# A change to a kernel

A Trainium2 kernel in Tile. Each change is traced through the code before it is run; then its result is given, and at the end why.

## The inputs

From the reference program:

~~~python
D_MODEL = 1024
BATCH = 1
SEQ = 512
DEPTH = 1
CHUNK = 64
POOL_WINDOWS = (2, 4, 8, 16)
N_POOL_GROUPS = len(POOL_WINDOWS)
POOL_WIDTH = D_MODEL // 2
POOL_GROUP_DIM = POOL_WIDTH // N_POOL_GROUPS
SSM_HEAD_DIM = 64
SSM_WIDTH = 3 * D_MODEL // 2
SSM_HEADS = SSM_WIDTH // SSM_HEAD_DIM
SSM_GROUPS = 4
SSM_STATE = 128
CONV_WIDTH = 4
MIX_WIDTH = POOL_WIDTH + SSM_WIDTH
CONV_CHANNELS = SSM_WIDTH + 2 * SSM_GROUPS * SSM_STATE
IN_PROJ_WIDTH = POOL_WIDTH + SSM_WIDTH + CONV_CHANNELS + SSM_HEADS
D_FF = 2816
FFN_RES_WEIGHT = 0.5
N_SUBLAYERS = 3
NORM_EPS = 1e-5
kernel_name = "hybrid_pool_ssd_macaron_adaln_block"
_first_inputs = setup_inputs
~~~

The reference program's inputs, by name, type and shape:

~~~text
x: float32 [1, 512, 1024]
c: float32 [1, 1024]
w_ada: float32 [1, 1024, 9216]
b_ada: float32 [1, 9216]
norm_g: float32 [1, 3, 1024]
ffn1_in: float32 [1, 1024, 5632]
ffn1_out: float32 [1, 2816, 1024]
w_in: float32 [1, 1024, 4632]
w_pool: float32 [1, 4, 128, 128]
pool_scale: float32 [1, 512]
conv_w: float32 [1, 4, 2560]
conv_b: float32 [1, 2560]
dt_bias: float32 [1, 24]
a_log: float32 [1, 24]
d_skip: float32 [1, 24]
ssm_norm_g: float32 [1, 1536]
w_out: float32 [1, 2048, 1024]
ffn2_in: float32 [1, 1024, 5632]
ffn2_out: float32 [1, 2816, 1024]
final_g: float32 [1024]
~~~

## The kernel

This version passes the check below.

~~~python
from contextlib import ExitStack
import numpy as np
import concourse.bass as bass
import concourse.tile as tile
from concourse import mybir
F32 = mybir.dt.float32
F32R = mybir.dt.float32r
I32 = mybir.dt.int32
AF = mybir.ActivationFunctionType
ALU = mybir.AluOpType
PSUM = bass.MemoryType.PSUM
P = 128
NT = 512
HT = 256
KD = 8
NPAIR = 22
PORTIONS = ((0, 8), (8, 16), (16, 22))
NHEAD = 24
NG = 4
NCHK = 4
EPS = 1e-5
NSTART = 3
RING = 6
RAW = 3
NBIG = 44
NTMP = 8
FULL = (0, NT)
HALVES = ((0, HT), (HT, NT))
C_C = 0
C_BADA = 8
C_NG = C_BADA + 72
C_FG = C_NG + 24
C_CW = C_FG + 8
C_CB = C_CW + 80
C_PS = C_CB + 20
C_SG = C_PS + 4
C_DS = C_SG + 12
C_DTB = C_DS + 12
C_AL = C_DTB + NHEAD
C_ID = C_AL + NHEAD
NVEC = C_ID + P
K_TRI = 0
K_MASK = 128
K_CNT = 640
K_SEL = 656
NCONST = K_SEL + NHEAD
class Weights:
    def __init__(self, nc, pool, units):
        self.nc, self.pool, self.units = nc, pool, units
        self.tiles = []
        self.used = 0
    def ensure(self, upto):
        nc = self.nc
        while len(self.tiles) < min(upto, len(self.units)):
            _, ap, n = self.units[len(self.tiles)]
            raw = self.pool.tile([P, 1024], F32, name="w_raw", tag="w_raw", bufs=RAW)
            lo = self.pool.tile([P, 1024], F32R, name="w_lo", tag="w_lo", bufs=RING)
            hi = self.pool.tile([P, 1024], F32R, name="w_hi", tag="w_hi", bufs=RING)
            nc.sync.dma_start(out=raw[:, :n], in_=ap)
            nc.scalar.copy(out=hi[:, :n], in_=raw[:, :n])
            nc.vector.tensor_tensor(out=lo[:, :n], in0=raw[:, :n], in1=hi[:, :n].bitcast(F32), op=ALU.subtract)
            self.tiles.append((hi, lo))
    def take(self, keys, ahead=RING):
        i = self.used
        self.ensure(max(i + len(keys), i + ahead))
        for j, key in enumerate(keys):
            assert self.units[i + j][0] == key, (self.units[i + j][0], key)
        self.used = i + len(keys)
        out = self.tiles[i:i + len(keys)]
        for j in range(i, i + len(keys)):
            self.tiles[j] = None
        return out
class Block:
    def __init__(self, ctx, tc, a):
        self.tc, self.nc, self.a = tc, tc.nc, a
        self.sb = ctx.enter_context(tc.tile_pool(name="sb", bufs=1))
        self.ps = ctx.enter_context(tc.tile_pool(name="ps", bufs=1, space=PSUM))
        self.W = Weights(self.nc, self.sb, self.plan())
        self.pending = None
    def big(self, dt=F32):
        return self.sb.tile([P, NT], dt, name="big", tag="big", bufs=NBIG)
    def tmp(self, dt=F32):
        return self.sb.tile([P, NT], dt, name="tmp", tag="tmp", bufs=NTMP)
    def bank(self, tag="mm"):
        return self.ps.tile([P, NT], F32, name="ps_" + tag, tag=tag, bufs={"mm": 4, "t": 2, "y": 2}[tag])
    def plan(self):
        a = self.a
        u = [(("s", k), a["w1s"][k], NSTART * 256) for k in range(KD)]
        def ffn(f, first):
            for pi, (p0, p1) in enumerate(PORTIONS):
                for j in range(max(p0, first), p1):
                    for ab in range(2):
                        u.append((("in", f, j, ab), a["ffn%d_in" % f][2 * j + ab], 1024))
                for m in range(KD):
                    u.append((("out", f, pi, m), a["ffn%d_out" % f][m, :, p0 * P:p1 * P], (p1 - p0) * P))
        def mix(t):
            u.append((("mix", t), a["w_in"][t], 1024))
        ffn(1, NSTART)
        for t in range(4):
            mix(t)
        u.append((("dt",), a["w_dt"], KD * NHEAD))
        for step in self.mixer_steps():
            if step[0] in ("conv", "z"):
                for t in self.mix_tiles(*step):
                    mix(t)
            elif step[0] == "out":
                k0, k1 = step[1], step[2]
                for m in range(KD):
                    u.append((("mo", k0, m), a["w_out"][m, :, k0 * P:k1 * P], (k1 - k0) * P))
        ffn(2, 0)
        return u
    @staticmethod
    def mixer_steps():
        return (("conv", 0), ("z", 0), ("ssd", 0), ("conv", 1), ("z", 1), ("out", 0, 7), ("ssd", 1),
                ("conv", 2), ("z", 2), ("ssd", 2), ("conv", 3), ("z", 3), ("ssd", 3), ("out", 7, 13), ("out", 13, 16))
    @staticmethod
    def mix_tiles(kind, g):
        if kind == "z":
            return [4 + 3 * g + i for i in range(3)]
        return [28 + g, 32 + g] + [16 + 3 * g + i for i in range(3)]
    def mm3(self, ps, w, wc, act, sl, first, last, mcols=P):
        hi, lo = w
        ahi, alo = act
        n = sl[1] - sl[0]
        s = slice(*sl)
        c = slice(wc * mcols, (wc + 1) * mcols)
        o = ps[0:mcols, 0:n]
        T = self.nc.tensor
        T.matmul(o, lhsT=hi[:, c], rhs=ahi[:, s], start=first, stop=False)
        T.matmul(o, lhsT=hi[:, c], rhs=alo[:, s], start=False, stop=False)
        T.matmul(o, lhsT=lo[:, c], rhs=ahi[:, s], start=False, stop=last)
    def split(self, src, hi, lo, sl=FULL):
        s = slice(*sl)
        n = sl[1] - sl[0]
        self.nc.scalar.copy(out=hi[:, s], in_=src[:, :n])
        self.nc.vector.tensor_tensor(out=lo[:, s], in0=src[:, :n], in1=hi[:, s].bitcast(F32), op=ALU.subtract)
    def inv_root(self, v, y, t, u):
        V = self.nc.vector
        V.tensor_scalar(out=y.bitcast(I32), in0=v.bitcast(I32), scalar1=-0.5, scalar2=float(0x5F3759DF),
                        op0=ALU.mult, op1=ALU.add)
        V.tensor_tensor(out=t, in0=y, in1=y, op=ALU.mult)
        V.tensor_tensor(out=t, in0=t, in1=v, op=ALU.mult)
        V.tensor_scalar(out=u, in0=t, scalar1=0.375, scalar2=-1.25, op0=ALU.mult, op1=ALU.add)
        V.tensor_tensor(out=u, in0=u, in1=t, op=ALU.mult)
        V.scalar_tensor_tensor(out=y, in0=u, scalar=1.875, in1=y, op0=ALU.add, op1=ALU.mult)
        V.tensor_tensor(out=t, in0=y, in1=y, op=ALU.mult)
        V.scalar_tensor_tensor(out=t, in0=t, scalar=-0.5, in1=v, op0=ALU.mult, op1=ALU.mult)
        V.scalar_tensor_tensor(out=y, in0=t, scalar=1.5, in1=y, op0=ALU.add, op1=ALU.mult)
    def rstd(self, acc, sl, count):
        nc = self.nc
        n = sl[1] - sl[0]
        ps = self.bank("t")
        nc.tensor.matmul(ps[:, :n], lhsT=self.ones, rhs=acc[:, sl[0]:sl[1]], start=True, stop=True)
        v, y, t, u = (self.tmp()[:, :n] for _ in range(4))
        nc.vector.tensor_scalar(out=v, in0=ps[:, :n], scalar1=1.0 / count, scalar2=EPS, op0=ALU.mult, op1=ALU.add)
        self.inv_root(v, y, t, u)
        return y
    def rstd_first(self, accs):
        nc = self.nc
        ps = self.bank("t")
        for c in range(NCHK):
            for i, acc in enumerate(accs):
                nc.tensor.matmul(ps[:, 2 * c:2 * c + 2], lhsT=acc[:, c * P:(c + 1) * P], rhs=self.ones[:, 0:2],
                                 start=i == 0, stop=i == len(accs) - 1)
        v, y, t, u = (self.sb.tile([P, 2 * NCHK], F32, name="root%d" % i) for i in range(4))
        nc.vector.tensor_scalar(out=v, in0=ps[:, 0:2 * NCHK], scalar1=1.0 / (KD * P), scalar2=EPS,
                                op0=ALU.mult, op1=ALU.add)
        self.inv_root(v, y, t, u)
        pb = self.bank("y")
        for c in range(NCHK):
            d = self.tmp()
            nc.vector.tensor_scalar(out=d[:, 0:P], in0=self.ident, scalar1=y[:, 2 * c:2 * c + 1], scalar2=None,
                                    op0=ALU.mult)
            nc.tensor.matmul(pb[:, c * P:(c + 1) * P], lhsT=self.ones, rhs=d[:, 0:P], start=True, stop=True)
        rs = self.big()
        nc.scalar.copy(out=rs, in_=pb)
        return rs
    def square_into(self, src, sl, acc, first):
        s = slice(*sl)
        if first:
            self.nc.scalar.activation(out=acc[:, s], in_=src, func=AF.Square)
            return
        q = self.tmp()[:, :sl[1] - sl[0]]
        self.nc.scalar.activation(out=q, in_=src, func=AF.Square)
        self.nc.vector.tensor_tensor(out=acc[:, s], in0=acc[:, s], in1=q, op=ALU.add)
    def ada_load(self, k):
        ws = []
        for q in range(4):
            w = self.big()
            self.nc.sync.dma_start(out=w, in_=self.a["ada0"][k, q])
            ws.append(w)
        self.W.ensure(k + 1)
        return ws
    def ada_first(self, k, ws):
        nc = self.nc
        pa = self.bank("t")
        for d in range(KD):
            o = 32 * (d % 4)
            nc.tensor.matmul(pa[o:o + 32, 0:HT], lhsT=self.sc32[:, d, :],
                             rhs=ws[d // 2][:, (d % 2) * HT:(d % 2 + 1) * HT], start=d < 4, stop=d >= 4)
        row = self.tmp()
        nc.scalar.copy(out=row[:, :HT], in_=pa[:, :HT])
        return row
    def ada_turn(self, k, row):
        nc = self.nc
        pt = self.bank("t")
        for j in range(2):
            nc.tensor.transpose(out=pt[:, j * P:(j + 1) * P], in_=row[:, j * P:(j + 1) * P], identity=self.ident)
        nc.vector.tensor_reduce(out=self.mod[:, 0:2, k],
                                in_=pt[:, :HT].rearrange("p (j q r) -> p j q r", j=2, r=32)[:, :, :, 0],
                                axis=mybir.AxisListType.X, op=ALU.add)
        nc.vector.tensor_tensor(out=self.mod[:, 0:2, k], in0=self.mod[:, 0:2, k], in1=self.bada[:, 0:2, k], op=ALU.add)
        nc.vector.scalar_tensor_tensor(out=self.gs[:, 0, k:k + 1], in0=self.mod[:, 1, k:k + 1], scalar=1.0,
                                       in1=self.ng[:, 0, k:k + 1], op0=ALU.add, op1=ALU.mult)
    def ada_rest(self):
        nc, V = self.nc, self.nc.vector
        for j in (2, 4, 3, 5, 7, 6, 8):
            row = None
            for h in range(2):
                acc = self.big()
                for q in range(KD):
                    w = self.big()
                    nc.sync.dma_start(out=w, in_=self.a["ada"][j - 2, h, q])
                    s = self.sc[:, q:q + 1]
                    if q == 0:
                        V.tensor_scalar(out=acc, in0=w, scalar1=s, scalar2=None, op0=ALU.mult)
                    else:
                        V.scalar_tensor_tensor(out=acc, in0=w, scalar=s, in1=acc, op0=ALU.mult, op1=ALU.add)
                    if q < KD - 1:
                        yield
                ps = self.bank("t")
                for i in range(4):
                    nc.tensor.matmul(ps[32 * i:32 * (i + 1), 0:P], lhsT=self.ones[:, 0:32],
                                     rhs=acc[:, i * P:(i + 1) * P], start=True, stop=True)
                row = self.tmp()
                nc.scalar.copy(out=row[:, 0:P], in_=ps[:, 0:P])
                for i in range(4):
                    o = 64 * h + 16 * i
                    nc.gpsimd.dma_start(out=self.mod[o:o + 16, j, :],
                                        in_=row[32 * i:32 * i + 1, 0:P].rearrange("o (p k) -> o p k", k=KD))
                if h == 0:
                    yield
            m = self.mod[:, j, :]
            V.tensor_tensor(out=m, in0=m, in1=self.bada[:, j, :], op=ALU.add)
            sub, typ = divmod(j, 3)
            if typ == 1:
                V.scalar_tensor_tensor(out=self.gs[:, sub, :], in0=m, scalar=1.0, in1=self.ng[:, sub, :],
                                       op0=ALU.add, op1=ALU.mult)
            elif typ == 2 and sub != 1:
                V.tensor_scalar(out=m, in0=m, scalar1=0.5, scalar2=None, op0=ALU.mult)
            yield
    def pump(self, n):
        for _ in range(n):
            next(self.bg, None)
    def modulate(self, sub, k, sl, rs, h, t=None):
        nc = self.nc
        n = sl[1] - sl[0]
        if t is None:
            t = self.tmp()[:, :n]
            nc.vector.tensor_tensor(out=t, in0=self.x[:, k, sl[0]:sl[1]], in1=rs, op=ALU.mult)
        h32 = self.tmp()[:, :n]
        nc.scalar.activation(out=h32, in_=t, func=AF.Identity, scale=self.gs[:, sub, k:k + 1],
                             bias=self.mod[:, 3 * sub, k:k + 1])
        self.split(h32, h[k][0], h[k][1], sl)
    def new_h(self):
        return [(self.big(F32R), self.big(F32R)) for _ in range(KD)]
    def norm_h(self, sub, halves=HALVES):
        h = self.new_h()
        with self.tc.high_priority():
            for sl in halves:
                rs = self.rstd(self.sacc, sl, KD * P)
                for k in range(KD):
                    self.modulate(sub, k, sl, rs, h)
        return h
    def add_out(self, ps, m, sl, gate, stats):
        n = sl[1] - sl[0]
        xs = self.x[:, m, sl[0]:sl[1]]
        self.nc.vector.scalar_tensor_tensor(out=xs, in0=ps[:, :n], scalar=self.mod[:, gate, m:m + 1], in1=xs,
                                            op0=ALU.mult, op1=ALU.add)
        if stats:
            self.square_into(xs, sl, self.sacc, m == 0)
    def out_proj(self, keys, acts, gate, last, late):
        nk = len(acts)
        full = KD - late if last else KD
        for m in range(full):
            (w,) = self.W.take(keys[m:m + 1])
            ps = self.bank()
            for k in range(nk):
                self.mm3(ps, w, k, acts[k], FULL, k == 0, k == nk - 1)
            self.add_out(ps, m, FULL, gate, last)
            self.pump(3)
        if full == KD:
            return
        ws = self.W.take(keys[full:])
        for sl in HALVES:
            for m in range(full, KD):
                ps = self.bank()
                for k in range(nk):
                    self.mm3(ps, ws[m - full], k, acts[k], sl, k == 0, k == nk - 1)
                self.add_out(ps, m, sl, gate, True)
    def glu(self, pa, pb, sl, g):
        nc = self.nc
        n = sl[1] - sl[0]
        sa = self.tmp()[:, :n]
        nc.scalar.activation(out=sa, in_=pa[:, :n], func=AF.Silu)
        g32 = self.tmp()[:, :n]
        nc.vector.tensor_tensor(out=g32, in0=sa, in1=pb[:, :n], op=ALU.mult)
        self.split(g32, g[0], g[1], sl)
    def new_act(self):
        return self.big(F32R), self.big(F32R)
    def pair(self, f, j, h, g):
        wa, wb = self.W.take([("in", f, j, 0), ("in", f, j, 1)])
        pa, pb = self.bank(), self.bank()
        for ps, w in ((pa, wa), (pb, wb)):
            for k in range(KD):
                self.mm3(ps, w, k, h[k], FULL, k == 0, k == KD - 1)
        self.glu(pa, pb, FULL, g)
    def pairs_by_halves(self, f, js, h, gs):
        ws = self.W.take([("in", f, j, ab) for j in js for ab in range(2)])
        for sl in HALVES:
            pss = [self.bank() for _ in ws]
            for k in range(KD):
                for ps, w in zip(pss, ws):
                    self.mm3(ps, w, k, h[k], sl, k == 0, k == KD - 1)
            for i, g in enumerate(gs):
                self.glu(pss[2 * i], pss[2 * i + 1], sl, g)
    def ffn(self, f, h, gate, first, pumps):
        for pi, (p0, p1) in enumerate(PORTIONS):
            gs = {j: self.new_act() for j in range(p0, p1)} if pi else self.g0
            j = p0 if pi else first
            while j < p1:
                if f == 2 and j == 0:
                    self.pairs_by_halves(f, (0, 1), h, (gs[0], gs[1]))
                    j = 2
                    continue
                self.pair(f, j, h, gs[j])
                self.pump(pumps + (pi == 0))
                j += 1
            last = pi == len(PORTIONS) - 1
            self.out_proj([("out", f, pi, m) for m in range(KD)], [gs[j] for j in range(p0, p1)], gate, last, 4)
    def start(self):
        nc, sb, a = self.nc, self.sb, self.a
        V, S = nc.vector, nc.scalar
        vec = sb.tile([P, NVEC], F32, name="vec")
        cst = sb.tile([P, NCONST], F32, name="cst")
        self.wpool = sb.tile([P, NT], F32, name="wpool")
        self.x = sb.tile([P, KD, NT], F32, name="x")
        for k in range(KD):
            nc.sync.dma_start(out=self.x[:, k, :], in_=a["x"][:, k, :])
            if k == 2:
                nc.sync.dma_start(out=vec, in_=a["vec"])
        self.cst = cst
        self.vec = vec
        self.bada = vec[:, C_BADA:C_BADA + 72].rearrange("p (j k) -> p j k", k=KD)
        self.ng = vec[:, C_NG:C_NG + 24].rearrange("p (j k) -> p j k", k=KD)
        self.ident = vec[:, C_ID:C_ID + P]
        self.tri = cst[:, K_TRI:K_TRI + P]
        ones = sb.tile([P, P], F32, name="ones")
        V.memset(ones, 1.0)
        self.ones = ones
        self.sc = sb.tile([P, KD], F32, name="sc")
        S.activation(out=self.sc, in_=vec[:, C_C:C_C + KD], func=AF.Silu)
        self.sc32 = sb.tile([P, KD, 32], F32, name="sc32")
        V.tensor_copy(out=self.sc32, in_=self.sc.broadcast_to([P, KD, 32]))
        self.mod = sb.tile([P, 9, KD], F32, name="mod")
        self.gs = sb.tile([P, 3, KD], F32, name="gs")
        self.sacc = sb.tile([P, NT], F32, name="sacc")
        warm = self.bank("y")
        for i in range(20):
            nc.tensor.matmul(warm[:, 0:P], lhsT=ones, rhs=ones, start=True, stop=True)
        accs = [self.sacc] + [self.big() for _ in range(2)]
        for k in range(KD):
            self.square_into(self.x[:, k, :], FULL, accs[max(0, k - 5)], k == 0 or k > 5)
        with self.tc.high_priority():
            rs = self.rstd_first(accs)
        h = self.new_h()
        pss = [self.bank() for _ in range(4)] + [self.bank("y") for _ in range(2)]
        rows, ts = {}, {}
        def load(k):
            if k < KD:
                rows[k] = self.ada_first(k, self.ada_load(k))
            else:
                self.W.ensure(k + 1)
        def scaled(k):
            ts[k] = self.tmp()
            V.tensor_tensor(out=ts[k], in0=self.x[:, k, :], in1=rs, op=ALU.mult)
        load(0)
        scaled(0)
        load(1)
        self.ada_turn(0, rows[0])
        self.modulate(0, 0, FULL, rs, h, ts[0])
        scaled(1)
        load(2)
        self.ada_turn(1, rows[1])
        self.modulate(0, 1, FULL, rs, h, ts[1])
        for k in range(KD):
            (w,) = self.W.take([("s", k)], ahead=1)
            for i in range(2 * NSTART):
                self.mm3(pss[i], w, i, h[k], FULL, k == 0, k == KD - 1)
                if i == 2 and k + 2 < KD:
                    scaled(k + 2)
                    self.ada_turn(k + 2, rows[k + 2])
                    self.modulate(0, k + 2, FULL, rs, h, ts[k + 2])
            load(k + 3)
        self.g0 = {j: self.new_act() for j in range(*PORTIONS[0])}
        for j in range(NSTART):
            self.glu(pss[2 * j], pss[2 * j + 1], FULL, self.g0[j])
        nc.sync.dma_start(out=cst, in_=a["cst"])
        nc.sync.dma_start(out=self.wpool, in_=a["w_pool"])
        self.bg = self.ada_rest()
        return h
    def mix_tile(self, t, h):
        (w,) = self.W.take([("mix", t)])
        ps = self.bank()
        for k in range(KD):
            self.mm3(ps, w, k, h[k], FULL, k == 0, k == KD - 1)
        return ps
    def pool_in(self, h):
        nc = self.nc
        ws = self.W.take([("mix", t) for t in range(4)])
        us = [self.big() for _ in range(4)]
        for sl in HALVES:
            pss = [self.bank() for _ in ws]
            for k in range(KD):
                for ps, w in zip(pss, ws):
                    self.mm3(ps, w, k, h[k], sl, k == 0, k == KD - 1)
            for ps, u in zip(pss, us):
                nc.scalar.copy(out=u[:, sl[0]:sl[1]], in_=ps[:, :HT])
        return us
    def pool_mix(self, us, acts):
        nc, V = self.nc, self.nc.vector
        for i, u in enumerate(us):
            win = 2 << i
            s, step = u, 1
            while step < win:
                d = self.tmp()
                V.tensor_tensor(out=d[:, step:], in0=s[:, step:], in1=s[:, :NT - step], op=ALU.add)
                V.tensor_copy(out=d[:, :step], in_=s[:, :step])
                s, step = d, 2 * step
            d = self.tmp()
            e = win - 1
            V.scalar_tensor_tensor(out=d[:, e:], in0=s[:, e:], scalar=1.0 / win, in1=u[:, e:],
                                   op0=ALU.mult, op1=ALU.subtract)
            V.tensor_tensor(out=d[:, :e], in0=s[:, :e], in1=self.cst[:, K_CNT:K_CNT + e], op=ALU.mult)
            V.tensor_tensor(out=d[:, :e], in0=d[:, :e], in1=u[:, :e], op=ALU.subtract)
            ps = self.bank("t")
            nc.tensor.matmul(ps, lhsT=self.wpool[:, i * P:(i + 1) * P], rhs=d, start=True, stop=True)
            m = self.tmp()
            nc.scalar.activation(out=m, in_=ps, func=AF.Identity, scale=self.vec[:, C_PS + i:C_PS + i + 1])
            self.split(m, *acts[i])
    def dt_all(self, h):
        nc, V, S, T = self.nc, self.nc.vector, self.nc.scalar, self.nc.tensor
        sb = self.sb
        (w,) = self.W.take([("dt",)])
        ps = self.bank()
        for k in range(KD):
            self.mm3(ps, w, k, h[k], FULL, k == 0, k == KD - 1, mcols=NHEAD)
        raw = self.tmp()
        S.copy(out=raw[0:NHEAD, :], in_=ps[0:NHEAD, :])
        pt = self.bank("t")
        NC = NCHK * NHEAD
        for c in range(NCHK):
            T.transpose(out=pt[:, c * NHEAD:(c + 1) * NHEAD], in_=raw[0:NHEAD, c * P:(c + 1) * P],
                        identity=self.ident[0:NHEAD, 0:NHEAD])
        def col(name):
            return sb.tile([P, NCHK, NHEAD], F32, name=name)
        def flat(t):
            return t.rearrange("p c h -> p (c h)")
        def rep(ap):
            return ap.rearrange("p (o h) -> p o h", o=1).broadcast_to([P, NCHK, NHEAD])
        ea = sb.tile([P, NHEAD], F32, name="ea")
        self.tc.keep_in_program_order(S.activation(out=ea, in_=self.vec[:, C_AL:C_AL + NHEAD], func=AF.Exp))
        xb, e, r, s, s2, p = (col("dt%d" % i) for i in range(6))
        V.tensor_tensor(out=xb, in0=pt[:, :NC].rearrange("p (c h) -> p c h", h=NHEAD),
                        in1=rep(self.vec[:, C_DTB:C_DTB + NHEAD]), op=ALU.add)
        V.scalar_tensor_tensor(out=e, in0=xb, scalar=-1.0, in1=xb, op0=ALU.mult, op1=ALU.min)
        S.activation(out=e, in_=e, func=AF.Exp)
        V.tensor_scalar(out=r, in0=e, scalar1=2.0, scalar2=None, op0=ALU.add)
        V.reciprocal(out=r, in_=r)
        V.tensor_tensor(out=s, in0=e, in1=r, op=ALU.mult)
        V.tensor_tensor(out=s2, in0=s, in1=s, op=ALU.mult)
        V.tensor_scalar(out=p, in0=s2, scalar1=1.0 / 15, scalar2=None, op0=ALU.mult)
        for n in (13, 11, 9, 7, 5, 3):
            V.scalar_tensor_tensor(out=p, in0=p, scalar=1.0 / n, in1=s2, op0=ALU.add, op1=ALU.mult)
        V.scalar_tensor_tensor(out=p, in0=p, scalar=1.0, in1=s, op0=ALU.add, op1=ALU.mult)
        V.tensor_scalar(out=xb, in0=xb, scalar1=0.0, scalar2=None, op0=ALU.max)
        self.dt = col("dt")
        V.scalar_tensor_tensor(out=self.dt, in0=p, scalar=2.0, in1=xb, op0=ALU.mult, op1=ALU.add)
        a2 = sb.tile([P, NCHK, 56], F32, name="a2")
        V.memset(a2, 0.0)
        for o in (0, 32):
            V.scalar_tensor_tensor(out=a2[:, :, o:o + NHEAD], in0=self.dt, scalar=-1.0, in1=rep(ea),
                                   op0=ALU.mult, op1=ALU.mult)
        pc = self.bank("t")
        T.matmul(pc[:, 0:NC], lhsT=self.tri, rhs=a2[:, :, 0:NHEAD], start=True, stop=True)
        pe = self.bank("t")
        T.matmul(pe[:, 0:NC], lhsT=self.ones, rhs=a2[:, :, 0:NHEAD], start=True, stop=True)
        self.ncs = col("ncs")
        S.mul(out=flat(self.ncs), in_=pc[:, 0:NC], mul=-1.0)
        self.dst = col("dst")
        V.tensor_tensor(out=flat(self.dst), in0=pe[:, 0:NC], in1=flat(self.ncs), op=ALU.add)
        S.activation(out=self.dst, in_=self.dst, func=AF.Exp)
        self.dec = col("dec")
        S.activation(out=flat(self.dec), in_=pe[:, 0:NC], func=AF.Exp)
        pr = self.bank("t")
        for c in range(NCHK):
            T.matmul(pr[0:56, c * P:(c + 1) * P], lhsT=a2[:, c, :], rhs=self.tri, start=True, stop=True)
        self.csr = sb.tile([56, NT], F32R, name="csr")
        S.copy(out=self.csr, in_=pr[0:56, :])
        V.tensor_tensor(out=self.csr[32:56, :], in0=pr[32:56, :], in1=self.csr[32:56, :].bitcast(F32),
                        op=ALU.subtract)
        self.sel = sb.tile([56, NHEAD], F32R, name="sel")
        S.copy(out=self.sel, in_=self.cst[0:56, K_SEL:K_SEL + NHEAD])
        self.selp = sb.tile([56, NHEAD, 64], F32R, name="selp")
        V.tensor_copy(out=self.selp, in_=self.cst[0:56, K_SEL:K_SEL + NHEAD].broadcast_to([56, NHEAD, 64]))
        self.maskr = sb.tile([P, NT], F32R, name="maskr")
        S.copy(out=self.maskr, in_=self.cst[:, K_MASK:K_MASK + NT])
        self.idr = sb.tile([P, P], F32R, name="idr")
        S.copy(out=self.idr, in_=self.ident)
    def conv(self, g, h):
        nc, V, S = self.nc, self.nc.vector, self.nc.scalar
        outs = []
        for t in self.mix_tiles("conv", g):
            i = t - 16
            ps = self.mix_tile(t, h)
            acc = self.tmp()
            def tap(j):
                return self.vec[:, C_CW + 4 * i + j:C_CW + 4 * i + j + 1]
            S.activation(out=acc, in_=ps, func=AF.Identity, scale=tap(3), bias=self.vec[:, C_CB + i:C_CB + i + 1])
            for s in range(1, 4):
                V.scalar_tensor_tensor(out=acc[:, s:], in0=ps[:, :NT - s], scalar=tap(3 - s), in1=acc[:, s:],
                                       op0=ALU.mult, op1=ALU.add)
            o = self.big()
            S.activation(out=o, in_=acc, func=AF.Silu)
            outs.append(o)
        return outs
    def ssd(self, g, bc, xss, zs, acts):
        nc, V, S, T = self.nc, self.nc.vector, self.nc.scalar, self.nc.tensor
        bt, ct = bc
        def c_(c):
            return slice(c * P, (c + 1) * P)
        pt = self.bank("t")
        for c in range(NCHK):
            T.transpose(out=pt[:, c_(c)], in_=bt[:, c_(c)], identity=self.ident)
        btok = self.big()
        S.copy(out=btok, in_=pt)
        pt = self.bank("t")
        for c in range(NCHK):
            T.matmul(pt[:, c_(c)], lhsT=bt[:, c_(c)], rhs=ct[:, c_(c)], start=True, stop=True)
        sc = self.big()
        S.copy(out=sc, in_=pt)
        ys = []
        acc = self.big()
        for i in range(3):
            h0 = 6 * g + 2 * i
            xs = xss[i]
            def heads(t, c0=0, c1=NCHK):
                return t[:, c0:c1, h0:h0 + 2].broadcast_to([P, c1 - c0, 2, 64])
            def v4(t):
                return t.rearrange("p (c h d) -> p c h d", h=2, d=64)
            pt = self.bank("t")
            for c in range(NCHK):
                T.transpose(out=pt[:, c_(c)], in_=xs[:, c_(c)], identity=self.ident)
            xd = self.big()
            V.tensor_tensor(out=v4(xd), in0=v4(pt), in1=heads(self.dt), op=ALU.mult)
            xe = self.big()
            V.tensor_tensor(out=v4(xe[:, :3 * P]), in0=v4(xd[:, :3 * P]), in1=heads(self.dst, 0, 3), op=ALU.mult)
            pst = self.bank("t")
            for c in range(3):
                T.matmul(pst[:, c_(c)], lhsT=btok[:, c_(c)], rhs=xe[:, c_(c)], start=True, stop=True)
            st = self.big()
            S.copy(out=st[:, c_(0)], in_=pst[:, c_(0)])
            for c in (1, 2):
                V.tensor_tensor(out=v4(st[:, c_(c)]), in0=v4(st[:, c_(c - 1)]), in1=heads(self.dec, c, c + 1),
                                op=ALU.mult)
                V.tensor_tensor(out=st[:, c_(c)], in0=st[:, c_(c)], in1=pst[:, c_(c)], op=ALU.add)
            yd = self.bank("y")
            for r in range(2):
                hd = h0 + r
                pd = self.bank("t")
                T.matmul(pd, lhsT=self.idr, rhs=self.maskr, start=True, stop=False)
                T.matmul(pd, lhsT=self.sel[:, hd:hd + 1].broadcast_to([56, P]), rhs=self.csr, start=False, stop=True)
                e = self.big()
                for c in range(NCHK):
                    S.activation(out=e[:, c_(c)], in_=pd[:, c_(c)], func=AF.Exp, bias=self.ncs[:, c, hd:hd + 1])
                m = self.big()
                V.tensor_tensor(out=m, in0=e, in1=sc, op=ALU.mult)
                for c in range(NCHK):
                    T.matmul(yd[64 * r:64 * (r + 1), c_(c)], lhsT=xd[:, c * P + 64 * r:c * P + 64 * (r + 1)],
                             rhs=m[:, c_(c)], start=True, stop=True)
            yo = self.bank("y")
            for c in range(3):
                T.matmul(yo[:, c_(c)], lhsT=st[:, c_(c)], rhs=ct[:, c_(c + 1)], start=True, stop=True)
            pe = self.bank("t")
            T.matmul(pe[:, :3 * P], lhsT=self.selp[:, h0:h0 + 2, :], rhs=self.csr[:, P:], start=True, stop=True)
            ec = self.tmp()
            S.activation(out=ec[:, :3 * P], in_=pe[:, :3 * P], func=AF.Exp)
            y = self.big()
            q = 3 * g + i
            V.scalar_tensor_tensor(out=y, in0=xs, scalar=self.vec[:, C_DS + q:C_DS + q + 1], in1=yd,
                                   op0=ALU.mult, op1=ALU.add)
            V.tensor_tensor(out=ec[:, :3 * P], in0=ec[:, :3 * P], in1=yo[:, :3 * P], op=ALU.mult)
            V.tensor_tensor(out=y[:, P:], in0=y[:, P:], in1=ec[:, :3 * P], op=ALU.add)
            V.tensor_tensor(out=y, in0=y, in1=zs[i], op=ALU.mult)
            self.square_into(y, FULL, acc, i == 0)
            ys.append(y)
        rs = self.rstd(acc, FULL, 3 * P)
        for i, y in enumerate(ys):
            q = 3 * g + i
            V.scalar_tensor_tensor(out=y, in0=y, scalar=self.vec[:, C_SG + q:C_SG + q + 1], in1=rs,
                                   op0=ALU.mult, op1=ALU.mult)
            self.split(y, *acts[i])
    def mixer(self, h):
        nc, sb = self.nc, self.sb
        us = self.pool_in(h)
        self.dt_all(h)
        acts = {i: self.new_act() for i in range(4)}
        self.pool_mix(us, acts)
        conv, z = {}, {}
        for step in self.mixer_steps():
            kind, g = step[0], step[1]
            if kind == "conv":
                conv[g] = self.conv(g, h)
            elif kind == "z":
                z[g] = []
                for t in self.mix_tiles("z", g):
                    ps = self.mix_tile(t, h)
                    o = self.big()
                    nc.scalar.activation(out=o, in_=ps, func=AF.Silu)
                    z[g].append(o)
                self.pump(2)
            elif kind == "ssd":
                o = [self.new_act() for _ in range(3)]
                for i in range(3):
                    acts[4 + 3 * g + i] = o[i]
                self.ssd(g, conv[g][:2], conv[g][2:], z[g], o)
            else:
                k0, k1 = step[1], step[2]
                last = k1 == 16
                self.out_proj([("mo", k0, m) for m in range(KD)], [acts[k] for k in range(k0, k1)], 5, last, 4)
    def finish(self):
        nc = self.nc
        for sl in HALVES:
            s = slice(*sl)
            rs = self.rstd(self.sacc, sl, KD * P)
            for k in range(KD):
                o = self.x[:, k, s]
                nc.vector.scalar_tensor_tensor(out=o, in0=o, scalar=self.vec[:, C_FG + k:C_FG + k + 1], in1=rs,
                                               op0=ALU.mult, op1=ALU.mult)
                nc.sync.dma_start(out=self.a["out"][:, k, s], in_=o)
    def run(self):
        h = self.start()
        self.ffn(1, h, 2, NSTART, 3)
        self.pump(1000)
        h = self.norm_h(1)
        self.mixer(h)
        h = self.norm_h(2)
        self.g0 = {j: self.new_act() for j in range(*PORTIONS[0])}
        self.ffn(2, h, 8, 0, 0)
        self.finish()
def constants():
    c = np.zeros((P, NCONST), np.float32)
    m, l = np.arange(P)[:, None], np.arange(P)[None, :]
    c[:, K_TRI:K_TRI + P] = m <= l
    c[:, K_MASK:K_MASK + NT] = np.tile(np.where(m <= l, 0.0, -1e30), (1, NCHK))
    c[:, K_CNT:K_CNT + 16] = 1.0 / np.arange(1, 17)
    for h in range(NHEAD):
        c[[h, 32 + h], K_SEL + h] = 1.0
    return c
def arrange(inputs):
    v = {n: np.asarray(a) for n, a in inputs.items()}
    a = {}
    a["x"] = v["x"][0].T.reshape(KD, P, NT).transpose(1, 0, 2)
    def cols(t):
        return t.reshape(-1, P).T
    vec = [cols(v["c"][0]), cols(v["b_ada"][0]), cols(v["norm_g"][0].reshape(-1)), cols(v["final_g"]),
           v["conv_w"][0].reshape(4, 20, P).transpose(2, 1, 0).reshape(P, 80), cols(v["conv_b"][0]),
           cols(v["pool_scale"][0]), cols(v["ssm_norm_g"][0]), cols(np.repeat(v["d_skip"][0], 64)),
           np.tile(v["dt_bias"][0], (P, 1)), np.tile(v["a_log"][0], (P, 1)),
           np.eye(P, dtype=np.float32)]
    a["vec"] = np.concatenate(vec, axis=1)
    assert a["vec"].shape == (P, NVEC)
    a["cst"] = constants()
    wa = v["w_ada"][0].reshape(KD, P, 9, KD, P)
    a["ada0"] = wa[:, :, 0:2].transpose(3, 1, 0, 2, 4).reshape(KD, P, 4, NT).transpose(0, 2, 1, 3)
    a["ada"] = wa[:, :, 2:].transpose(2, 0, 1, 4, 3).reshape(7, KD, P, 2, NT).transpose(0, 3, 1, 2, 4)
    def w_in(t):
        t = t[0].reshape(KD, P, 2, NPAIR, P)
        return t.transpose(3, 2, 1, 0, 4).reshape(2 * NPAIR, P, KD * P)
    def w_out(t):
        return t[0].reshape(-1, P, KD, P).transpose(2, 1, 0, 3).reshape(KD, P, -1)
    a["ffn1_in"] = w_in(v["ffn1_in"])
    a["w1s"] = a["ffn1_in"][:2 * NSTART].reshape(2 * NSTART, P, KD, P).transpose(2, 1, 0, 3).reshape(KD, P, -1)
    a["ffn2_in"] = w_in(v["ffn2_in"])
    a["ffn1_out"] = w_out(v["ffn1_out"])
    a["ffn2_out"] = w_out(v["ffn2_out"])
    a["w_out"] = w_out(v["w_out"])
    wi = v["w_in"][0]
    a["w_in"] = wi[:, :36 * P].reshape(KD, P, 36, P).transpose(2, 1, 0, 3).reshape(36, P, KD * P)
    a["w_dt"] = wi[:, 36 * P:].reshape(KD, P, NHEAD).transpose(1, 0, 2).reshape(P, KD * NHEAD)
    a["w_pool"] = v["w_pool"][0].transpose(1, 0, 2).reshape(P, NT)
    return {n: np.ascontiguousarray(t) for n, t in a.items()}
def kernel(**inputs):
    import concourse.bacc as bacc
    from concourse.bass_utils import run_bass_kernel_spmd
    nc = bacc.Bacc("TRN2", target_bir_lowering=False, num_devices=1)
    arrays, aps = {}, {}
    for name, t in arrange(inputs).items():
        arrays["in_%s_dram" % name] = t
        aps[name] = nc.dram_tensor("in_%s_dram" % name, t.shape, mybir.dt.from_np(t.dtype), kind="ExternalInput").ap()
    aps["out"] = nc.dram_tensor("out_0_dram", (P, KD, NT), F32, kind="ExternalOutput").ap()
    with tile.TileContext(nc) as tc, tc.manual_schedule(engines={mybir.EngineType.SP}), ExitStack() as ctx:
        Block(ctx, tc, aps).run()
    r = run_bass_kernel_spmd(nc, [arrays], core_ids=[0])
    out = r.results[0]["out_0_dram"]
    return np.ascontiguousarray(out.transpose(1, 0, 2).reshape(KD * P, NT).T)[None]
~~~

## The check

Each version is built for the chip and then run in the instruction-level simulator with its race detector on. The run must end, and the outputs must be finite and agree with the reference within bounds. A version can fail by a data race, a semaphore race, a deadlock, NaN or inf, wrong values, a read of memory that it has not written, or a refusal by the build. The simulator fills memory that was never written with NaN and refuses most reads of bytes that still belong to an earlier tile. Tile gives a tile its slot at its first write; tiles of one tag take their slots in the order in which the code first writes them, while other ready work may be reordered; a deadlock over slots is found when the kernel is built.

## Change 1, to the kernel above

~~~diff
--- before.py
+++ after.py
@@ -47,16 +47,24 @@
 class Weights:
     def __init__(self, nc, pool, units):
         self.nc, self.pool, self.units = nc, pool, units
+        self.raw = []
         self.tiles = []
         self.used = 0
+    def load(self, upto):
+        while len(self.raw) < min(upto, len(self.units)):
+            _, ap, n = self.units[len(self.raw)]
+            raw = self.pool.tile([P, 1024], F32, name="w_raw", tag="w_raw", bufs=RAW)
+            self.nc.sync.dma_start(out=raw[:, :n], in_=ap)
+            self.raw.append(raw)
     def ensure(self, upto):
         nc = self.nc
         while len(self.tiles) < min(upto, len(self.units)):
-            _, ap, n = self.units[len(self.tiles)]
-            raw = self.pool.tile([P, 1024], F32, name="w_raw", tag="w_raw", bufs=RAW)
+            i = len(self.tiles)
+            n = self.units[i][2]
+            self.load(i + 1)
+            raw, self.raw[i] = self.raw[i], None
+            hi = self.pool.tile([P, 1024], F32R, name="w_hi", tag="w_hi", bufs=RING)
             lo = self.pool.tile([P, 1024], F32R, name="w_lo", tag="w_lo", bufs=RING)
-            hi = self.pool.tile([P, 1024], F32R, name="w_hi", tag="w_hi", bufs=RING)
-            nc.sync.dma_start(out=raw[:, :n], in_=ap)
             nc.scalar.copy(out=hi[:, :n], in_=raw[:, :n])
             nc.vector.tensor_tensor(out=lo[:, :n], in0=raw[:, :n], in1=hi[:, :n].bitcast(F32), op=ALU.subtract)
             self.tiles.append((hi, lo))
@@ -158,8 +166,8 @@
     def rstd_first(self, accs):
         nc = self.nc
         ps = self.bank("t")
-        for c in range(NCHK):
-            for i, acc in enumerate(accs):
+        for i, acc in enumerate(accs):
+            for c in range(NCHK):
                 nc.tensor.matmul(ps[:, 2 * c:2 * c + 2], lhsT=acc[:, c * P:(c + 1) * P], rhs=self.ones[:, 0:2],
                                  start=i == 0, stop=i == len(accs) - 1)
         v, y, t, u = (self.sb.tile([P, 2 * NCHK], F32, name="root%d" % i) for i in range(4))
@@ -172,9 +180,7 @@
             nc.vector.tensor_scalar(out=d[:, 0:P], in0=self.ident, scalar1=y[:, 2 * c:2 * c + 1], scalar2=None,
                                     op0=ALU.mult)
             nc.tensor.matmul(pb[:, c * P:(c + 1) * P], lhsT=self.ones, rhs=d[:, 0:P], start=True, stop=True)
-        rs = self.big()
-        nc.scalar.copy(out=rs, in_=pb)
-        return rs
+        return pb
     def square_into(self, src, sl, acc, first):
         s = slice(*sl)
         if first:
@@ -189,7 +195,7 @@
             w = self.big()
             self.nc.sync.dma_start(out=w, in_=self.a["ada0"][k, q])
             ws.append(w)
-        self.W.ensure(k + 1)
+        self.W.load(k + 1)
         return ws
     def ada_first(self, k, ws):
         nc = self.nc
@@ -368,40 +374,43 @@
         warm = self.bank("y")
         for i in range(20):
             nc.tensor.matmul(warm[:, 0:P], lhsT=ones, rhs=ones, start=True, stop=True)
-        accs = [self.sacc] + [self.big() for _ in range(2)]
+        accs = [self.sacc] + [self.big() for _ in range(3)]
         for k in range(KD):
-            self.square_into(self.x[:, k, :], FULL, accs[max(0, k - 5)], k == 0 or k > 5)
-        with self.tc.high_priority():
-            rs = self.rstd_first(accs)
-        h = self.new_h()
-        pss = [self.bank() for _ in range(4)] + [self.bank("y") for _ in range(2)]
-        rows, ts = {}, {}
+            self.square_into(self.x[:, k, :], FULL, accs[max(0, k - 4)], k == 0 or k > 4)
+        loads = {}
         def load(k):
             if k < KD:
-                rows[k] = self.ada_first(k, self.ada_load(k))
+                loads[k] = self.ada_load(k)
             else:
-                self.W.ensure(k + 1)
-        def scaled(k):
-            ts[k] = self.tmp()
-            V.tensor_tensor(out=ts[k], in0=self.x[:, k, :], in1=rs, op=ALU.mult)
-        load(0)
-        scaled(0)
-        load(1)
-        self.ada_turn(0, rows[0])
-        self.modulate(0, 0, FULL, rs, h, ts[0])
-        scaled(1)
-        load(2)
-        self.ada_turn(1, rows[1])
-        self.modulate(0, 1, FULL, rs, h, ts[1])
+                self.W.load(k + 1)
+        def prepare(k):
+            t = self.tmp()
+            V.tensor_tensor(out=t, in0=self.x[:, k, :], in1=rs, op=ALU.mult)
+            self.ada_turn(k, rows[k])
+            self.modulate(0, k, FULL, rs, h, t)
+            self.W.ensure(k + 1)
+        rows = {}
+        h = self.new_h()
+        for k in range(3):
+            load(k)
+        rs = self.rstd_first(accs)
+        rows[0] = self.ada_first(0, loads[0])
+        prepare(0)
+        rows[1] = self.ada_first(1, loads[1])
+        prepare(1)
+        rows[2] = self.ada_first(2, loads[2])
+        pss = [self.bank() for _ in range(4)] + [self.bank("y") for _ in range(2)]
         for k in range(KD):
+            load(k + 3)
             (w,) = self.W.take([("s", k)], ahead=1)
             for i in range(2 * NSTART):
                 self.mm3(pss[i], w, i, h[k], FULL, k == 0, k == KD - 1)
                 if i == 2 and k + 2 < KD:
-                    scaled(k + 2)
-                    self.ada_turn(k + 2, rows[k + 2])
-                    self.modulate(0, k + 2, FULL, rs, h, ts[k + 2])
-            load(k + 3)
+                    prepare(k + 2)
+                elif i == 2:
+                    self.W.ensure(k + 3)
+            if k + 3 < KD:
+                rows[k + 3] = self.ada_first(k + 3, loads[k + 3])
         self.g0 = {j: self.new_act() for j in range(*PORTIONS[0])}
         for j in range(NSTART):
             self.glu(pss[2 * j], pss[2 * j + 1], FULL, self.g0[j])
@@ -649,7 +658,9 @@
                                                op0=ALU.mult, op1=ALU.mult)
                 nc.sync.dma_start(out=self.a["out"][:, k, s], in_=o)
     def run(self):
-        h = self.start()
+        E = mybir.EngineType
+        with self.tc.manual_schedule(engines={E.PE, E.Activation, E.DVE, E.SP}):
+            h = self.start()
         self.ffn(1, h, 2, NSTART, 3)
         self.pump(1000)
         h = self.norm_h(1)
~~~

### Trace

1. Hunks in order.
 - `Weights`: new list `raw` and method `load`. `ensure` calls `load(i + 1)`, clears `self.raw[i]`, and allocates `w_hi` before `w_lo`. Tags: `w_raw` (3 slots), `w_hi` and `w_lo` (6 each).
 - `rstd_first` matmuls: the `c` and `i` loops are swapped. They write columns 0..7 of one `"t"` bank.
 - `rstd_first` return: the copy of `pb` into a `big` tile is removed, and the `"y"` bank itself is returned.
 - `ada_load`: `W.ensure(k + 1)` becomes `W.load(k + 1)`.
 - `start`: four accumulators instead of three, with threshold `k - 4`. `prepare` replaces `scaled`. All three first loads precede `rstd_first`, and `pss` is allocated after `ada_first(2)`.
 - Main loop: `load(k + 3)` moves to the top and `ada_first(k + 3)` stays at the bottom. Trips without a `prepare` call `W.ensure(k + 3)`.
 - `run`: `start` runs under `manual_schedule` for PE, Activation, DVE and SP.

2. Raw slots, with RAW = 3. Loads 0, 1 and 2 fill them. In trip k=0, `load(3)` first writes unit 3 and needs unit 0 read. `prepare(0)` already issued `ensure(1)`, which reads raw 0 on Activation and DVE. Trip k=4 loads unit 7 and needs unit 4, which `prepare(4)` ensured in trip 2. Trip k=5 loads unit 8 and needs unit 5, ensured in trip 3. Trip k=7 calls `load(10)`, hence `W.load(11)`, and writes unit 10; unit 7 was ensured by `prepare(7)` in trip 5. Every needed reader stands earlier in program order.

3. Could `w_hi`/`w_lo` stall? `prepare(k + 2)` ensures unit k+2, so in trip k units k, k+1 and k+2 are live out of six slots. Trip 6 creates unit 8, which needs unit 2's slot, last used in trip 2. Trip 7 creates unit 9, which needs unit 3's. In `take`, `max(i + 1, i + 1)` finds unit k already there. No stall arises here.

4. Accumulators: k=0..4 go to `accs[0]`, and 5, 6, 7 go to `accs[1]`, `[2]`, `[3]`. `first` is true for k=0 and k>4, so each accumulator is initialised. Nothing is lost in SBUF.

5. `big` slots at the start: 3 accumulators, 12 ada tiles, and 16 for `h`, which is 31. `load(3)` brings 35 of 44. Later loads reuse slots of ada tiles already read by `ada_first`. `g0` adds 16 after the loop, when ada tiles and accumulators are done. These counts fit.

6. The swapped matmul loop: `start=i == 0`. For i=0, starts go out for c=0, 1, 2, 3 in columns 0:2, 2:4, 4:6 and 6:8 of one bank, all 128 partitions. The Trainium skill's PSUM page states that a matmul with the first flag clears the written bits over the whole 2 KiB bank in the quadrants written. After c=3 only columns 6:8 have their bits set. For i=1, c=0 arrives with `start=False` on clear bits and overwrites the contribution of `sacc`; c=1 and c=2 do the same, while c=3 adds. Trips i=2 and i=3 then add normally. Tokens 0..383 therefore lose the squares of k=0..4, five eighths of the sum, and their root is about 1.6 times too large. On a chip this is a certain numeric fault if the kernel reaches execution. The earlier order finished each c before the next start, so it kept its sums.

7. The returned bank: is `pb` a legal operand? The multiply has `in0=self.x[:, k, :]` in SBUF and `in1=rs` in PSUM, on DVE. One PSUM input is allowed, so the operand is legal.

8. How long does `pb` live? `bank` gives `"y": 2`. First writes of this tag in code order are `warm`, `pb`, `pss[4]`, `pss[5]`. `warm` takes slot 0 and `pb` takes slot 1. `warm` has no reader and is finished, so `pss[4]` can take slot 0 at k=0, i=4. `pss[5]` is first written at k=0, i=5 and needs the other slot, since `pss[4]` accumulates until k=7.

9. When is slot 1 released? `rs` is read by `V.tensor_tensor(out=t, in0=self.x[:, k, :], in1=rs, op=ALU.mult)` in every `prepare`. Calls 0 and 1 precede the loop, and call 2 is in trip k=0 at i=2. Calls 3, 4, 5, 6 and 7 are in trips 1 to 5. The last reader therefore stands in trip 5, while `pss[5]` wants the slot in trip 0.

10. Could the later readers run ahead of that matmul? `start` is under `manual_schedule(engines={E.PE, E.Activation, E.DVE, E.SP})`, so these queues keep the written order. After `prepare(3)`'s multiply, next in DVE's queue is the `tensor_reduce` of `ada_turn(3)`. That reads `pt`, written by PE transposes in trip k=1, behind the blocked `pss[5]` matmul on PE. DVE cannot get past it to `prepare(7)`'s multiply.

11. The cycle: PE matmul into `pss[5]` (k=0, i=5) waits for release of `pb`; release waits for the DVE multiply of `prepare(7)`; DVE order waits for the reduce of `ada_turn(3)`; that waits for PE transposes after the matmul. The removed lines `rs = self.big()` and `nc.scalar.copy(out=rs, in_=pb)` were what let the bank go early. The remaining banks do not help, because `"mm"` has four slots for `pss[0..3]` and `"t"` is a separate tag.

12. Remaining place: `"t"`, two slots. The norm bank, each `pa` and each `pt` are consumed by Activation or DVE before a third is needed, and none is held across trips. No further block appears there.

13. Ranking: two certain faults. On a chip the written-bit loss would give finite wrong values, but only after a successful build. The slot cycle on tag `"y"` is met while the kernel is built, since slots are assigned then and the order is fixed by hand. The forecast is a deadlock found before any value is computed.

Verdict before the run: it deadlocks (chance of passing: 2 in 100).

### Result

The version deadlocked.

~~~text
DeadlockException: Deadlock detected!
Tile ps_y_287 (needed by I-329, InstMatmult from kernel.py::137) is waiting for a slot of tag 'y' of pool 'ps' (bufs=2); all of that tag's slots are held by ps_y_204, ps_y_286.
If the tiles on a line above must be live at the same time, raise bufs= for their tag or give some of them another tag.
  line 723, in kernel: with tile.TileContext(nc) as tc, tc.manual_schedule(engines={mybir.EngineType.SP}), ExitStack() as ctx:
~~~

## Trying a fix

Steps 8 to 11 found it: `ps_y_287` is `pss[5]`, whose `InstMatmult` lacks a `'y'` slot; holders `ps_y_204` and `ps_y_286` are `pb` and `pss[4]`. `return pb` set it off; the evacuating copy must return. Step 6's clearing fault needs one first flag for the shared bank.

~~~diff
--- before.py
+++ after.py
@@ -170,5 +170,5 @@
             for c in range(NCHK):
                 nc.tensor.matmul(ps[:, 2 * c:2 * c + 2], lhsT=acc[:, c * P:(c + 1) * P], rhs=self.ones[:, 0:2],
-                                 start=i == 0, stop=i == len(accs) - 1)
+                                 start=i == 0 and c == 0, stop=i == len(accs) - 1)
         v, y, t, u = (self.sb.tile([P, 2 * NCHK], F32, name="root%d" % i) for i in range(4))
         nc.vector.tensor_scalar(out=v, in0=ps[:, 0:2 * NCHK], scalar1=1.0 / (KD * P), scalar2=EPS,
@@ -181,5 +181,7 @@
                                     op0=ALU.mult)
             nc.tensor.matmul(pb[:, c * P:(c + 1) * P], lhsT=self.ones, rhs=d[:, 0:P], start=True, stop=True)
-        return pb
+        rs = self.big()
+        nc.scalar.copy(out=rs, in_=pb)
+        return rs
     def square_into(self, src, sl, acc, first):
         s = slice(*sl)
~~~

The Activation copy frees `pb` before `pss[5]` is written, so no later `prepare` holds a `'y'` slot. The copy raises the `big` peak from 35 to 36 of 44. With one starting matmul the other three column pairs meet clear bits, overwrite once and then add, which keeps the accumulator-first order. The main risk is that the check refuses a group without its own start; a smaller one is another block in the manual order, though the traced raw, ring and `'t'` orders close. Chance of passing: 82 in 100.

The patched version stopped with an error in the simulator.

~~~text
RuntimeError: I-187: start=False matmul into ps_t_173 outside an open accumulation group in that PSUM bank (none started, already stopped, or the data belongs to another group): missing start=True?
~~~

### A second try, on top of the first

The first fault is gone: the build now ends and the run reaches the simulator. The patch for step 6 fell short. `I-187` is a `start=False` matmul into `ps_t_173`, likely the norm bank of `rstd_first`. With `start=i == 0 and c == 0`, only the first matmul starts an accumulation group, and `stop=i == len(accs) - 1` stops it at i=3, c=0; `I-187`, the fourteenth matmul after `ps_t_173`, is the next one, i=3, c=1, a `start=False` matmul after the group has already stopped, which the check refuses. A start for every c under the swapped loops clears the bits of the sums still open in that bank. So if each column pair has its own start, its whole sum must be done before the next start. Only the swapped loops prevent that. Putting c outside again, with `start=i == 0`, supplies both in the single `"t"` bank; four banks would exceed that tag's two slots.

~~~diff
--- before.py
+++ after.py
@@ -167,8 +167,8 @@
         nc = self.nc
         ps = self.bank("t")
-        for i, acc in enumerate(accs):
-            for c in range(NCHK):
+        for c in range(NCHK):
+            for i, acc in enumerate(accs):
                 nc.tensor.matmul(ps[:, 2 * c:2 * c + 2], lhsT=acc[:, c * P:(c + 1) * P], rhs=self.ones[:, 0:2],
-                                 start=i == 0 and c == 0, stop=i == len(accs) - 1)
+                                 start=i == 0, stop=i == len(accs) - 1)
         v, y, t, u = (self.sb.tile([P, 2 * NCHK], F32, name="root%d" % i) for i in range(4))
         nc.vector.tensor_scalar(out=v, in0=ps[:, 0:2 * NCHK], scalar1=1.0 / (KD * P), scalar2=EPS,
~~~

Each pair of columns now runs i=0 to 3 from its own start to its stop, and the next start clears only bits of a finished sum, whose data stays. That is the form the passing version used, with a fourth accumulator added. No tile, slot or wait is added, and the build already ended with these tiles. What remains is a later fault in the simulator that `I-187` hid, such as a race or wrong values; the traced counts show none. Chance of passing: 93 in 100.

The patched version passed the check.

The last run confirms that the copy ends the deadlock and that the sums pass with c outside; it was not run on a chip. The patch cures both faults. It gives up the accumulator-first overlap and the direct reads of `pb`; the loads, `prepare` and the manual order stay. Raising `bufs` for `"y"` is no other place, since 4 + 2 + 2 fills all eight banks. The first try's "needs one first flag" is false: the passing form has one per c. The first try's "peak" of 35 and then 36 `big` tiles is no measured peak: it adds up every tile drawn by `load(3)`, with all of `h` before it is written and with accumulators and ada tiles that have already been read.

## Why change 1 failed

The deciding rule is that a slot frees only after its tile's last use, which for `pb` is a read. It comes from the first message together with the code's `bufs` and order. Before the change, `nc.scalar.copy(out=rs, in_=pb)` was the bank's only reader, so the bank was free before `pss[5]`, whatever `prepare` came later.

The second fault has two rules. By the Trainium skill's PSUM page, a first flag clears the written bits of the whole bank in the quadrants written, so a sum still open there is overwritten by its next matmul. By the same page, one first flag for groups in disjoint columns would give right sums. The check is stricter: in the first try it refused a `start=False` matmul outside an open group, the one after the stop at i=3, c=0. Keeping c outside meets both, since each sum ends before the next start.

On a chip. The build stops while the instructions are being ordered, so no program exists and nothing reaches a chip.

The trace in hindsight. Steps 8 to 11 decided the deadlock: two `"y"` slots, last reader of `pb` in trip 5, `pss[5]` wanted in trip 0, and the PE and DVE orders between them. Step 10 took from the name `manual_schedule` that those queues keep the written order; the deadlock fits this.

The fault of step 6, in its own form with `start=i == 0` under the swapped loops, was not run: the deadlock hid it, and the first try changed that flag. The PSUM page supports it: the inverse root grows by a factor of about the square root of 8/3, or 1.63, if the eight squares are of like size. Whether the check would have given wrong values or refused a matmul, no run shows.

To carry over. When a change drops an SBUF copy and hands out the PSUM bank itself, find the bank's last reader and compare it with the first write of the next tile of that tag that needs its slot, following the fixed engine orders between them. When matmul accumulation loops over columns of one bank are swapped, recheck which start flags clear the written bits of groups still open, and whether the check accepts a group without a start of its own.
